# A change to a kernel

A Trainium2 kernel in raw Bass. Each change is traced through the code before it is run; then its result is given, and at the end why.

## The inputs

From the reference program:

~~~python
D_MODEL = 1024
BATCH = 1
SEQ = 1024
DEPTH = 2
DEC_BATCH = 8
DEC_SEQ = 8
PAST_LEN = 8192
PAGE_SIZE = 128
N_EVEN = (DEPTH + 1) // 2
N_ODD = DEPTH // 2
HG_HEADS = 4
HG_KDIM = 128
HG_VDIM = D_MODEL // 2 // HG_HEADS
HG_QDIM = HG_HEADS * HG_KDIM
HG_WIDTH = HG_HEADS * HG_VDIM
MLA_HEADS = 4
QK_NOPE = 128
QK_ROPE = 64
V_HEAD = 128
Q_LORA = 384
KV_LORA = 256
LAT_DIM = KV_LORA + QK_ROPE
MLA_WIDTH = MLA_HEADS * V_HEAD
MLA_SCALE = (QK_NOPE + QK_ROPE) ** -0.5
ROPE_THETA = 10000.0
Q_BLOCK = 128
NEG_BIG = -1e30
TINY = 1e-30
GLA_HEADS = 4
GLA_KEY = D_MODEL // 2
GLA_VAL = D_MODEL
GLA_HK = GLA_KEY // GLA_HEADS
GLA_HV = GLA_VAL // GLA_HEADS
GATE_RANK = 16
GATE_TAU = 16.0
D_FF = 4 * D_MODEL
CHUNK = 64
EPS = 1e-6
EVEN_SPLIT = [HG_QDIM, HG_QDIM, HG_WIDTH, HG_WIDTH, Q_LORA, KV_LORA, QK_ROPE]
EVEN_COLS = sum(EVEN_SPLIT)
ODD_SPLIT = [GLA_KEY, GLA_KEY, GLA_VAL, GLA_VAL, GATE_RANK]
ODD_COLS = sum(ODD_SPLIT)
kernel_name = 'hybrid_hgrn2_mla_gla_decode_step'
~~~

The reference program's inputs, by name, type and shape:

~~~text
x_prompt: float32 [1, 1024, 1024]
x_sample: float32 [8, 8, 1024]
cache_mla: float32 [1, 640, 128, 320]
state_hgrn: float32 [1, 8, 4, 128, 128]
state_gla: float32 [1, 8, 4, 128, 256]
page_table: int32 [8, 64]
norm_mix: float32 [2, 1024]
norm_mlp: float32 [2, 1024]
norm_final: float32 [1024]
w_in_even: float32 [1, 1024, 2752]
lower_bounds: float32 [1, 512]
hgrn_norm: float32 [1, 128]
q_norm: float32 [1, 384]
w_uq: float32 [1, 384, 768]
kv_norm: float32 [1, 256]
w_uk: float32 [1, 4, 256, 128]
w_uv: float32 [1, 4, 256, 128]
w_out_even: float32 [1, 1024, 1024]
w_in_odd: float32 [1, 1024, 3088]
w_alpha2: float32 [1, 16, 512]
b_alpha: float32 [1, 512]
gla_norm: float32 [1, 256]
w_out_odd: float32 [1, 1024, 1024]
w_up: float32 [2, 1024, 4096]
w_down: float32 [2, 4096, 1024]
~~~

## The kernel

This version passes the check below. Parts that the changes do not touch are left out, as marked.

~~~python
import math
from contextlib import ExitStack
import numpy as np
import concourse.bass as bass
from concourse import mybir
F32 = mybir.dt.float32
F32R = mybir.dt.float32r
I32 = mybir.dt.int32
ACT = mybir.ActivationFunctionType
ALU = mybir.AluOpType
AX = mybir.AxisListType
P = 128
D = 1024
KD = D // P
SEQ = 1024
NB, TS = 8, 8
NS = NB * TS
T = SEQ + NS
HEADS = 4
# ... lines 20 to 24 left out
Q_LORA, KV_LORA, ROPE = 384, 256, 64
LAT = KV_LORA + ROPE
PAGES = 64
# ... lines 28 to 33 left out
LEVELS = [1, 2, 4, 8, 16, 32, 64]
Z_Q, Z_F, Z_I, Z_G, Z_CQ, Z_CKV, Z_KR = 0, 512, 1024, 1536, 2048, 2432, 2688
# ... lines 36 to 40 left out
class Stage:
# ... lines 42 to 49 left out
    def sb(self, name, shape, dt=F32):
        return self.stack.enter_context(self.nc.sbuf_tensor(f"{self.name}_{name}", shape, dt))
# ... lines 52 to 55 left out
    def ps(self, name, shape, dt=F32):
        return self.stack.enter_context(self.nc.psum_tensor(f"{self.name}_{name}", shape, dt))
    def sem(self, name):
        self.sems.append(self.nc.alloc_semaphore(f"{self.name}_{name}"))
        return self.sems[-1]
    def carried(self, name):
        return self.nc.alloc_semaphore(f"{self.name}_{name}")
    def take_over(self, sems):
        self.sems += sems
# ... lines 65 to 68 left out
def mm3(pe, out, w_hi, w_lo, x_hi, x_lo, first, last, onto=False):
# ... lines 70 to 80 left out
        const_in, filled = s.sem("const_in"), s.sem("filled")
        K.first_in, K.x_in = s.carried("first_in"), [s.carried(f"x_in{k}") for k in range(KD)]
# ... lines 83 to 161 left out
    def __init__(self, s, K, sq, own=None):
        self.K, self.sq, self.own = K, sq, own
# ... lines 164 to 194 left out
        self.K, self.sq = K, sq
# ... lines 196 to 248 left out
    for step in range(KD + LAG):
# ... lines 250 to 268 left out
def mlp_stage(nc, K, name, norm, w_up, w_down, following):
    PAIRS, HALF = FF // (2 * P), T // 2
    C = HALF // 2
    N = len(PRODUCTS)
    at = {p: n for n, p in enumerate(PRODUCTS)}
    BLOCKS, GROUPS = PAIRS // 2, KD // 2
    UNITS = BLOCKS * GROUPS
# ... lines 276 to 282 left out
    STEPS_UP = len(UP)
    DOWN = [(v, p) for v in range(UNITS) for p in PRODUCTS]
    STEPS = STEPS_UP + len(DOWN)
# ... lines 286 to 292 left out
    with Stage(nc, name) as s:
# ... lines 294 to 353 left out
        def slot(i):
            if i < STEPS_UP:
                return slot_of_cut(cut(i))
            k = (i - STEPS_UP) % SLOTS_DOWN
            return [w[:, k // 2, (k % 2) * 2 * P:(k % 2 + 1) * 2 * P].rearrange("p (k n) -> p k n", n=P) for w in (w_hi, w_lo)]
# ... lines 359 to 391 left out
        FIRST_FORMS = {1: (0, 0), 2: (1, 0), 3: (1, 1), B12: (0, 1)}
# ... lines 393 to 902 left out
def even_stage(nc, K, M, following):
    GROUPS = [("q", i) for i in range(HEADS)] + [("cq", i) for i in range(3)] + [("ckv", i) for i in range(2)] + [("kr", 0)]
# ... lines 905 to 914 left out
    with Stage(nc, "even") as s:
# ... lines 916 to 932 left out
        M.z_stored = [16 * len(STORED[i::2]) for i in range(2)]
# ... lines 934 to 940 left out
        LATENTS = dict(q=(0, 3, Q_LORA, norm_q), kv=(3, 2, KV_LORA, norm_kv))
# ... lines 942 to 978 left out
        def _(act):
# ... lines 980 to 988 left out
            def squares(n, name):
                slot, count, _, _ = LATENTS[name]
# ... lines 991 to 1032 left out
        def _(dve):
# ... lines 1034 to 1063 left out
            def normalise(n, name):
                slot, count, _, weight = LATENTS[name]
# ... lines 1066 to 1126 left out
def latent_stage(nc, K, M):
# ... lines 1128 to 1147 left out
    with Stage(nc, "latent") as s:
# ... lines 1149 to 1154 left out
        ring = [s.ps(f"bank{i}", [P, 512]) for i in range(RB)]
        filled, read_act, read_dve = s.sem("filled"), s.sem("read_act"), s.sem("read_dve")
# ... lines 1157 to 1160 left out
        hq, logf, hk, sig = (K.xT[:, i, :] for i in (M.HQ, M.LOGF, M.HK, M.SIG))
        block = s.block()
        x_rot = [M.qpe[:, 0, :], M.qpe[:, 1, :], M.kpe]
        def bank_of(name):
            return ring[at[name] % RB]
# ... lines 1166 to 1187 left out
        def _(pe):
# ... lines 1189 to 1211 left out
            for n in range(8):
                h, side = n // 2, n % 2
# ... lines 1214 to 1295 left out
        def _(dve):
# ... lines 1297 to 1319 left out
            def mix_gate():
                dve.wait_ge(sig_made, 2)
                dve.wait_ge(lb_made, 6)
                dve.tensor_scalar(logf, logf, M.lb[:, 4, 0:1], M.lb[:, 3, 0:1], ALU.mult, ALU.add).then_inc(f_mixed, 1)
                dve.wait_ge(f_mixed, 1)
                dve.tensor_scalar(logf, logf, TINY, None, ALU.max).then_inc(f_clamped, 1)
# ... lines 1326 to 1335 left out
            for name, reader in USES[NC:]:
                if reader == "D" and name[0] == "rot":
                    turn(name)
                elif reader == "D":
                    copies(dve, lambda o, x: dve.tensor_copy(o, x), name, read_dve)
                if name == ("q", 0, 0):
                    lower_bounds()
                if name == ("v", 6):
# ... lines 1344 to 1349 stand in the diff
    HALF = 512
    SUM_AT = 6
# ... lines 1352 to 1355 left out
    with Stage(nc, "pattn") as s:
# ... lines 1357 to 1361 left out
        S = [s.ps(f"S{i}", [P, SEQ]) for i in range(2)]
        PT = s.ps("PT", [P, 8, P])
        O = [s.ps(f"O{i}", [P, 512]) for i in range(2)]
        q_swapped = s.sem("q_swapped")
# ... lines 1366 to 1371 stand in the diff
        table_in, index_made, starts_in, q_silu, clamped = (s.sem(n) for n in (
            "table_in", "index_made", "starts_in", "q_silu", "clamped"))
        page_in = [s.sem(f"page_in{i}") for i in range(M.AHEAD)]
        block = s.block()
        @block.sync
        def _(sp):
            sp.dma_start(pages[:], K.page_table.broadcast_to([P, NB * PAGES])).then_inc(table_in, 16)
            sp.dma_start(unit[:], K.c_unit).then_inc(table_in, 16)
# ... lines 1380 to 1385 stand in the diff
            sp.wait_ge(rows_out, 32)
        @block.gpsimd
        def _(pool):
            parts = M.index.shape[1] * P // pages.shape[1] // 8
            pool.wait_ge(table_in, 32)
# ... lines 1391 to 1395 left out
            for g in range(M.AHEAD):
                pool.indirect_dma_start(M.lat[:, g, :], None, cached_rows(K),
                                        bass.IndirectOffsetOnAxis(ap=M.index[:, g:g + 1], axis=0)).then_inc(page_in[g], 16)
            hq = K.xT[:, M.HQ, :]
            pool.tensor_tensor(hq, hq, K.xT[:, M.SIG, :], ALU.mult).then_inc(q_silu, 1)
# ... lines 1401 to 1405 left out
        def _(dve):
# ... lines 1407 to 1429 left out
            def running_sum():
                logf = K.xT[:, M.LOGF, :]
                dve.wait_ge(starts_in, 16)
                dve.tensor_scalar(logf, logf, 0.0, None, ALU.min).then_inc(clamped, 1)
                dve.wait_ge(clamped, 1)
                dve.tensor_tensor_scan(K.xT[:, M.HB, :], K.xT[:, 7, :], logf, 0.0, ALU.mult, ALU.add)
# ... lines 1436 to 1478 left out
        def _(pe):
            def score(n):
# ... lines 1481 to 1490 left out
                for c, (k0, kn) in enumerate(chunks):
                    side = own if not wide(n) else c
# ... lines 1493 to 1529 left out
def even_mix_stage(nc, K, M):
    Q = HEADS * TS
    GR, BL = 4, 4
    STEPS = NB * PAGES // (GR * BL)
    PER = STEPS // NB
# ... lines 1535 to 1542 stand in the diff
    C = SEQ // P
    L, LS, UC = len(LEVELS) + 1, 4, 4
    SLOTS = 2 * STEPS // HEADS
    LEAD = 4
# ... lines 1547 to 1566 left out
        for step in range(STEPS):
# ... lines 1568 to 1581 left out
            copied_at[name] = copies[reader]
    def sigmoids_at(step):
# ... lines 1584 to 1592 stand in the diff
        nm_new = s.sb("nm_new", [Q, NB])
        newmask = p[0:Q, :].rearrange("q (b t) -> q b t", b=NB)
        sn = pT[0:Q, :, :].rearrange("q n t -> q (n t)").rearrange("q (b t) -> q b t", b=NB)
        hq, logf, hk, hb, soft, q_dec = (K.xT[:, i, :] for i in (M.HQ, M.LOGF, M.HK, M.HB, 4, 5))
        x = [K.xT[:, 6, :], K.xT[:, 7, :]]
        gate_sig, ho = x
        dec = s.sb("dec", [P, 2, T])
        sq, rstd = dec[:, 0, :], dec[:, 1, :]
        vg = s.sb("vg", [P, T])
        k_tok, v_tok = s.sb("k_tok", [P, C + 1, P]), s.sb("v_tok", [P, C + 1, P])
# ... lines 1603 to 1608 stand in the diff
        KB = [s.ps(f"KB{i}", [P, 512]) for i in range(KT)]
# ... lines 1610 to 1616 stand in the diff
        scored, gm_made, topped, expd, rescaled = (s.sem(n) for n in ("scored", "gm_made", "topped", "expd", "rescaled"))
        valued, gathered = s.sem("valued"), s.sem("gathered")
        sn_made, sn_masked, sn_topped, nm_made, pn_made = (s.sem(n) for n in (
            "sn_made", "sn_masked", "sn_topped", "nm_made", "pn_made"))
        h_const, h_norm, f_in, q_in, v_in, gate_in, s0_in = (s.sem(n) for n in (
            "h_const", "h_norm", "f_in", "q_in", "v_in", "gate_in", "s0_in"))
        ho_stored, s0_stored, state_stored, row_back = (s.sem(n) for n in ("ho_stored", "s0_stored", "state_stored", "row_back"))
# ... lines 1624 to 1626 left out
        q_silu, q_ready, logged, clamped, b_made, k_diff, expb_out, k_decay = (s.sem(n) for n in (
            "q_silu", "q_ready", "logged", "clamped", "b_made", "k_diff", "expb_out", "k_decay"))
        q_dec_made, k_dec_made, diffed, decayed, x_made, paired, a_out = (s.sem(n) for n in (
            "q_dec_made", "k_dec_made", "diffed", "decayed", "x_made", "paired", "a_out"))
        s_made, h_valued, h_o_out, rstd_out, own_made, us_out = (s.sem(n) for n in (
            "s_made", "h_valued", "h_o_out", "rstd_out", "own_made", "us_out"))
        gate_made, normed, final, last_made = (s.sem(n) for n in ("gate_made", "normed", "final", "last_made"))
        s.take_over(M.o_stored)
        block = s.block()
        def row(base, h):
            return slice(base + h * P, base + (h + 1) * P)
# ... lines 1638 to 1643 left out
        def ring_slot(i):
            return M.lat[:, i, :] if i < M.AHEAD else lat[:, i - M.AHEAD, :]
        def latents(step, j):
# ... lines 1647 to 1652 stand in the diff
            kind, h, n = name if len(name) == 3 else (*name, 0)
            if kind == "U":
                return s_made, C * h + UC * n + UC
            if kind == "S":
                return us_out, 2 * h + n + 1
# ... lines 1658 to 1698 stand in the diff
            sp.wait_ge(diffed, 7 * HEADS)
            sp.wait_ge(ho_stored, 16 * (HEADS - 1))
            for h in range(HEADS - 1):
                sp.dma_start(K.xT[:, h, :], K.mix[row(0, h), :]).then_inc(row_back, 16)
            for h, free in enumerate((None, None, (h_valued, 2 * HEADS), (gate_made, HEADS))):
                if free is not None:
                    sp.wait_ge(*free)
                sp.dma_start(K.xT[:, 3 + h, 0:SEQ], K.mix[row(4 * P, h), 0:SEQ]).then_inc(row_back, 16)
            store_s0(HEADS - 1)
            sp.wait_ge(state_stored, 16 * HEADS)
            sp.wait_ge(s0_stored, 16 * HEADS)
            sp.wait_ge(row_back, 16 * (2 * HEADS - 1))
        @block.gpsimd
        def _(pool):
            with nc.allow_non_contiguous_dma(reason="norm weights, once"):
                pool.dma_start(w_norm[:], K.hgrn_norm[0].rearrange("(c p) -> p c", p=P)).then_inc(h_norm, 16)
            def fetch(step):
                for j in range(GR):
                    g = step * GR + j
                    pool.indirect_dma_start(ring_slot(g % RING), None, cached_rows(K),
                                            bass.IndirectOffsetOnAxis(ap=index[:, g:g + 1], axis=0)).then_inc(lat_in[g % RING], 16)
# ... lines 1720 to 1747 left out
            def slot(n):
                for h in range(HEADS):
                    own_slot = n + LEAD - SLOTS * h
                    if own_slot == -1 and h:
                        prepare_q(h)
                    if 4 <= own_slot <= 10:
                        difference(h, own_slot - 4)
                    if own_slot == 11:
                        own_values(h)
                    if own_slot == 14:
                        gate_silu(h)
# ... lines 1759 to 1773 left out
        def _(pe):
            def bank(name):
                if at[name] >= KT:
                    pe.wait_ge(*emptied(USES[at[name] - KT][0]))
# ... lines 1778 to 1805 stand in the diff
                pe.wait_ge(expd, step + 1)
                for n in range(BL):
                    end = pe.transpose(b[:, n * P:(n + 1) * P], p[:, n * P:(n + 1) * P], K.ident[:])
# ... lines 1809 to 1814 stand in the diff
                    if 2 * (step + 1) == SLOTS * h + 16 - LEAD:
                        pe.wait_ge(h_o_out, h + 1)
                    if h and 2 * (step + 1) == SLOTS * h + 4 - LEAD:
                        pe.wait_ge(a_out, L * h + 1)
# ... lines 1819 to 1888 left out
            def slot(n):
                for h in range(HEADS):
                    own_slot = n + LEAD - SLOTS * h
                    if own_slot == first_level_at(h):
                        level(h, 0)
                    if 7 <= own_slot <= 13:
                        level(h, own_slot - 6)
                    if own_slot == VALUES_AT:
                        pe.wait_ge(v_in, 16 * h + 16)
                        turn_tokens(h, "v", vg)
                    if own_slot == 9:
                        pe.wait_ge(k_dec_made, h + 1)
                        turn_tokens(h, "d", soft)
                    if own_slot == 11:
                        chunk_states(h, 0)
                    if own_slot == 13:
                        chunk_states(h, 1)
                    if own_slot == 15:
                        head_values(h)
                    if own_slot == 17:
                        head_end(h)
            for b in range(NB):
                for c, w in ((0, P), (1, P), (2, ROPE)):
                    k = M.ckv_new[:, c, :] if c < 2 else M.kpe_new[0:ROPE, :]
                    end = pe.matmul(S[0:Q, b * NS:(b + 1) * NS], M.qs[0:w, c, b, :, :].rearrange("p h t -> p (h t)"), k,
                                    start=(c == 0), stop=(c == 2))
# ... lines 1915 to 1921 stand in the diff
                score(step)
                slot(2 * step)
                if step:
                    turn_p(step - 1)
                if later:
# ... lines 1927 to 1934 left out
            turn_p(STEPS - 1)
            value(STEPS - 1)
        @block.scalar
        def _(act):
            def copy_keys(step, u):
# ... lines 1940 to 1946 stand in the diff
                    act.wait_ge(*filled(("p", step - 1)))
                sums = den if step % PER == 0 else gsum
                act.activation(p[:], S[:], ACT.Exp, bias=nm[:, step:step + 1], scale=SCALE,
# ... lines 1950 to 1953 left out
            def copy_p(step):
# ... lines 1955 to 1959 left out
                act.activation(pT[:].rearrange("p n q -> p (n q)"), bank_of(("p", step))[:], ACT.Copy).then_inc(read_act, 1)
            def sigmoids(h):
                if h:
                    act.wait_ge(f_in, 16 * h)
                if h:
                    act.wait_ge(x_made, 7 * h)
# ... lines 1966 to 2028 left out
            def slot(n):
                for h in range(HEADS):
                    own_slot = n + LEAD - SLOTS * h
                    if own_slot == 16:
                        head_out(h)
                    if own_slot == 14:
                        gate_sigmoid(h)
                    if own_slot == 1 and h:
                        log_gate(h)
                    if own_slot == 4:
                        decay_forms(h)
                    if own_slot == 5:
                        key_decay(h)
                    if own_slot == VALUES_AT:
                        copy_values(h)
                    if own_slot == 9:
                        copy_decayed_keys(h)
                    if 5 <= own_slot <= 11:
                        decays(h, own_slot - 5)
                for h in range(HEADS):
                    own_slot = n + LEAD - SLOTS * h
                    if own_slot == 17:
                        mean_logs(h)
                    if own_slot == 18:
                        root(h)
            def shift(form, to, chunk, frm):
                act.activation(q[to:to + ROPE, form, :, :],
                               M.qs[frm:frm + ROPE, chunk, :, :, :].rearrange("p b h t -> p b (h t)"), ACT.Copy).then_inc(q_made, 1)
            def after_copies(n):
                for h in range(1, HEADS):
                    if n + LEAD - SLOTS * h == -2:
                        sigmoids(h)
            shift(2, 0, 2, 0)
            shift(3, ROPE, 0, 0)
            shift(4, 0, 0, ROPE)
# ... lines 2064 to 2069 stand in the diff
                slot(n)
            for b in range(NB):
# ... lines 2072 to 2076 left out
            for step in range(STEPS):
                later = step + 1 < STEPS
# ... lines 2079 to 2092 left out
                slot(2 * step + 1)
            copy_p(STEPS - 1)
        @block.vector
        def _(dve):
            def copy_keys(step, u):
# ... lines 2098 to 2104 stand in the diff
                out = m if step % PER == 0 else gm
                dve.tensor_reduce(out[:, col], S[:], AX.X, ALU.max).then_inc(gm_made, 1)
                dve.wait_ge(gm_made, step + 1)
                if step % PER == 0:
                    dve.tensor_scalar(nm[:, col], m[:, col], -SCALE, None, ALU.mult).then_inc(topped, 1)
                else:
                    dve.tensor_tensor(m[:, col], m[:, before], gm[:, col], ALU.max)
                    dve.tensor_scalar(nm[:, col], gm[:, col], m[:, before], -SCALE, ALU.max, ALU.mult).then_inc(topped, 1)
            def gather(step):
                col, before = slice(step, step + 1), slice(step - 1, step)
# ... lines 2115 to 2125 left out
            def mix_gate(h):
                dve.wait_ge(f_sig, h)
                dve.tensor_scalar(logf, logf, lb[:, 4, h:h + 1], lb[:, 3, h:h + 1], ALU.mult, ALU.add).then_inc(f_mixed, 1)
                dve.wait_ge(f_mixed, h)
# ... lines 2130 to 2139 stand in the diff
                dve.tensor_tensor_scan(hb, starts[:], logf, 0.0, ALU.mult, ALU.add).then_inc(b_made, 1)
            def to_chunk_end(h):
                if h:
                    dve.wait_ge(b_made, h)
# ... lines 2144 to 2149 left out
            def decayed_queries(h):
# ... lines 2151 to 2156 left out
                dve.tensor_tensor(q_dec, hq, q_dec, ALU.mult).then_inc(q_dec_made, 1)
# ... lines 2158 to 2196 left out
            def states(h, n):
# ... lines 2198 to 2202 left out
                for c in range(n * UC, n * UC + UC):
# ... lines 2204 to 2210 left out
                    end.then_inc(s_made, 1)
            def sample_states(h):
                dve.wait_ge(h_valued, 2 * h + 2)
                for j in range(2):
                    dve.wait_ge(*filled(("S", h, j)))
# ... lines 2216 to 2221 left out
                    end.then_inc(us_out, 1)
            def normalise(h):
                dve.wait_ge(rstd_out, h + 1)
                dve.wait_ge(h_o_out, h + 1)
                dve.scalar_tensor_tensor(out=ho, in0=ho, scalar=w_norm[:, 0:1], in1=rstd, op0=ALU.mult, op1=ALU.mult
                                         ).then_inc(normed, 1)
            def apply_gate(h):
# ... lines 2229 to 2243 stand in the diff
                        decayed_queries(h)
                    if own_slot == 6:
                        decayed_keys(h)
                    if own_slot == (4 if h else 7):
                        keep(h, 0)
                    if 8 <= own_slot <= 14:
                        keep(h, own_slot - 7)
                    if 6 <= own_slot <= 12:
                        scale(h, own_slot - 6)
                    if own_slot == 18:
                        normalise(h)
                for h in range(HEADS):
                    if n + LEAD - SLOTS * h == 19:
                        apply_gate(h)
            def bank_slot(n):
                for h in range(HEADS):
                    own_slot = n + LEAD - SLOTS * h
                    if own_slot == 11:
                        states(h, 0)
                    if own_slot == 13:
                        states(h, 1)
# ... lines 2265 to 2271 stand in the diff
                dve.wait_ge(fold_made, n - 1)
                dve.tensor_tensor(fold[:], fold[:], K.ident[:, n * Q:(n + 1) * Q], ALU.add).then_inc(fold_made, 1)
            for u in DVE_UNITS:
                copy_keys(0, u)
            dve.wait_ge(mask_in, 16)
            dve.wait_ge(sn_made, 1)
            dve.tensor_tensor(sn, S[0:Q, :].rearrange("p (b t) -> p b t", b=NB), newmask, ALU.add).then_inc(sn_masked, 1)
# ... lines 2279 to 2289 left out
            for step in range(STEPS):
                later = step + 1 < STEPS
                slot(2 * step)
                maxima(step)
                if later:
                    copy_keys(step + 1, 1)
                if step:
# ... lines 2297 to 2305 stand in the diff
    GROUPS = [("R", 0), ("R", 1), ("A", 0), ("R", 2), ("R", 3), ("R", 4)]
    for h in range(HEADS):
# ... lines 2308 to 2316 left out
    FORMS = len(LEVELS) + 2
    K_DEC, Q_DEC = len(LEVELS), len(LEVELS) + 1
    LS = 4
# ... lines 2320 to 2337 left out
    with Stage(nc, "odd") as s:
# ... lines 2339 to 2358 left out
        gate_in, starts_in, logit_made, biased = (s.sem(n) for n in ("gate_in", "starts_in", "logit_made", "biased"))
        abs_out, sig_out, soft_out, log_sig, clamped, b_made = (s.sem(n) for n in (
# ... lines 2361 to 2371 left out
        def form(h, n):
# ... lines 2373 to 2486 left out
        def _(dve):
# ... lines 2488 to 2528 left out
            def scale(h, n):
# ... lines 2530 to 2536 left out
                if n == Q_DEC:
                    C = SEQ // P
# ... lines 2539 to 2635 left out
def gla_stage(nc, K, G):
    VC = 2
    V = VC * P
    C = SEQ // P
    L, LS = len(LEVELS) + 1, 4
    ITEMS, FB, RB = L + 1, G.FB, 5
    QW = 32
    K_DEC, Q_DEC = len(LEVELS), len(LEVELS) + 1
    UC = 512 // V
    SLOTS = L
# ... lines 2646 to 2684 left out
    with Stage(nc, "gla") as s:
# ... lines 2686 to 2692 left out
        state, s0 = s.sb("state", [P, C, V]), s.sb("s0", [P, 2, NB, V])
# ... lines 2694 to 2696 left out
        HB, PB = s.ps("HB", [P, C, P]), s.ps("PB", [P, 512])
        ring = [s.ps(f"R{i}", [P, 512]) for i in range(RB)]
        pair = [PB[0:NS, 0:NS], PB[0:NS, NS:2 * NS]]
        f_in = [s.sem(f"f_in{i}") for i in range(FB)]
        norm_in, cleared, own4_made = s.sem("norm_in"), s.sem("cleared"), s.sem("own4_made")
        k_in, v_in, q_in, gate_in, s0_in = (s.sem(n) for n in ("k_in", "v_in", "q_in", "gate_in", "s0_in"))
        filled, read_act, read_dve = s.sem("filled"), s.sem("read_act"), s.sem("read_dve")
        paired, a_out, s_made, o_read, o_summed, own_made, us_made = (s.sem(n) for n in (
            "paired", "a_out", "s_made", "o_read", "o_summed", "own_made", "us_made"))
        rstd_out, gate_made, normed, final = (s.sem(n) for n in ("rstd_out", "gate_made", "normed", "final"))
        state_stored = s.sem("state_stored")
        s0_stored, last_gate_in = [s.sem(f"s0_stored{i}") for i in range(2)], s.sem("last_gate_in")
# ... lines 2709 to 2713 left out
        def bank_of(name):
            return ring[at[name] % RB]
# ... lines 2716 to 2792 left out
        def _(pool):
# ... lines 2794 to 2814 left out
            def store_state(h):
                pool.wait_ge(s_made, C * h + C)
                pool.dma_start(K.gla_prompt[h, :, :], state[:, C - 1, :]).then_inc(state_stored, 16)
            def store_s0(h):
                pool.wait_ge(us_made, 4 * h + 4)
                pool.dma_start(K.gla_sample[:, h, :, :].rearrange("b k v -> k b v"), s0[:, h % 2, :, :]).then_inc(s0_stored[h % 2], 16)
# ... lines 2821 to 2954 left out
        def _(act):
            def value_out(h, part):
                vc, side = part // 2, part % 2
# ... lines 2958 to 2974 left out
            def copy_keys(h):
                for g in range(3):
                    wait_filled(act, ("k", h, g))
                    if h and g == 2:
                        wait_filled(act, ("S", h - 1, 3))
                    b = bank_of(("k", h, g))
                    if g < 2:
                        act.activation(k_tok[:, 4 * g:4 * g + 4, :].rearrange("p c k -> p (c k)"), b[:], ACT.Copy
                                       ).then_inc(read_act, 1)
                    else:
                        act.activation(k_tok[0:NS, C, :], b[0:NS, 0:P], ACT.Copy).then_inc(read_act, 1)
# ... lines 2986 to 3117 left out
def even_out_stage(nc, K, M, following):
    N, GR = KD, 4
    Q = HEADS * TS
# ... lines 3121 to 3128 left out
        last = s.sb("last", [NB, 2, P + Q])
# ... lines 3130 to 3347 left out
def odd_out_stage(nc, K, G, following):
    N, VC, LAST = KD, 2, 6
    V = VC * P
    with Stage(nc, "oddout") as s:
# ... lines 3352 to 3361 left out
        o_summed, mean_made, logged, rstd_out, normed, final = (s.sem(n) for n in (
# ... lines 3363 to 3503 left out
def first_mixers(nc, K, between, following):
    with ExitStack() as stack:
        M = Kit()
        def keep(on, name, shape, dt=F32):
            return on.enter_context(nc.sbuf_tensor(f"mla_{name}", shape, dt))
# ... lines 3509 to 3515 stand in the diff
        with ExitStack() as prompt:
# ... lines 3517 to 3519 left out
            even_stage(nc, K, M, between)
# ... lines 3521 to 3526 left out
        Q, M.PER = HEADS * TS, PAGES // 16
        M.fold, M.acc = keep(stack, "fold", [P, Q]), keep(stack, "acc", [P, NB, KV_LORA])
        M.m, M.den = keep(stack, "m", [P, NB * M.PER]), keep(stack, "den", [P, NB * M.PER])
        M.pn, M.m_new, M.den_new = keep(stack, "pn", [Q, NB, NS]), keep(stack, "m_new", [Q, NB]), keep(stack, "den_new", [Q, NB])
        even_mix_stage(nc, K, M)
        even_out_stage(nc, K, M, following)
def second_mixer(nc, K, between, following):
    with ExitStack() as stack:
        G = Kit()
        def keep(name, shape, dt=F32):
# ... lines 3537 to 3540 left out
        L = len(LEVELS) + 1
# ... lines 3542 to 3549 left out
        def keep(name, shape, dt=F32):
            return stack.enter_context(nc.sbuf_tensor(name, shape, dt))
        K.xT = keep("xT", [P, KD, T])
        K.ident, K.ones = keep("ident", [P, P]), keep("ones", [P, P])
        K.norms, K.eps = keep("norms", [P, 4, KD]), keep("eps", [P, 1])
        K.first, K.acc = keep("first", [P, KD * P]), keep("acc", [P, T])
# ... lines 3556 to 3565 left out
def constants():
    f = np.float32
    pos = np.concatenate([np.arange(SEQ)] + [PAGES * P + np.arange(TS)] * NB)
    inv = (ROPE_THETA ** (-np.arange(ROPE // 2) / (ROPE // 2))).astype(f)
    ang = (pos.astype(f)[None, :] * inv[:, None]).astype(np.float64)
    cos = np.tile(np.cos(ang), (4, 1)).astype(f)
    sin = np.tile(np.concatenate([-np.sin(ang), np.sin(ang)]), (2, 1)).astype(f)
    rot = np.zeros((P, P), f)
    rot[np.arange(P) ^ (ROPE // 2), np.arange(P)] = 1
    i = np.arange(P)
    s, t = i[:, None], i[None, :]
    causal = np.where(t <= s, 0, NEG).astype(f)
    tok, row = np.arange(NS), np.arange(HEADS * TS)
    seen = ((tok[None, None, :] // TS == np.arange(NB)[None, :, None])
            & (tok[None, None, :] % TS <= (row % TS)[:, None, None]))
    pairs = [s == t] + [(s // (2 * m) == t // (2 * m)) & (s % (2 * m) < m) & (t % (2 * m) >= m) for m in LEVELS]
    starts = np.ones((P, T), f)
    starts[:, 0:SEQ:P] = 0
    starts[:, SEQ::TS] = 0
    return dict(c_ident=np.eye(P, dtype=f), c_cos=cos, c_sin=sin, c_rot=rot, c_causal=causal,
                c_newmask=np.where(seen, 0, NEG).astype(f), c_levels=np.stack(pairs, 1).astype(np.int32),
                c_starts=starts, c_own=(tok[:, None] // TS == np.arange(NB)[None, :]).astype(f),
                c_unit=(i % 32).astype(f)[:, None])
def turned_tokens(x_prompt, x_sample):
    rows = np.concatenate([x_prompt[0], x_sample.reshape(NS, D)])
# ... lines 3591 to 3596 stand in the diff
               gla_state_sample=(1, NB, HEADS, P, 2 * P))
def bind(nc, a, o):
# ... lines 3599 to 3604 stand in the diff
    K.w_up, K.w_down, K.w_uq, K.w_uk, K.w_uv = a["w_up"], a["w_down"], a["w_uq"], a["w_uk"], a["w_uv"]
    K.q_norm, K.kv_norm, K.hgrn_norm, K.gla_norm = a["q_norm"], a["kv_norm"], a["hgrn_norm"], a["gla_norm"]
    K.lower_bounds, K.w_alpha2, K.b_alpha = a["lower_bounds"], a["w_alpha2"], a["b_alpha"]
    K.c_ident, K.c_cos, K.c_sin, K.c_rot, K.c_causal = a["c_ident"], a["c_cos"], a["c_sin"], a["c_rot"], a["c_causal"]
    K.c_newmask, K.c_levels, K.c_starts, K.c_own = a["c_newmask"], a["c_levels"], a["c_starts"], a["c_own"]
    K.c_unit = a["c_unit"]
    K.x_turned, K.c_norms = a["x_turned"], a["c_norms"]
    K.z = nc.dram_tensor("projections", [Z_ROWS, T], F32, kind="Internal").ap()
    K.mix = nc.dram_tensor("mixed", [D, T], F32, kind="Internal").ap()
    K.forms = nc.dram_tensor("forms", [HEADS, len(LEVELS) + 2, P, T], F32, kind="Internal").ap()
    K.hidden = nc.dram_tensor("hidden", [len(PRODUCTS), FF // (2 * P), P, T // 2], F32, kind="Internal").ap()
    K.x_save = nc.dram_tensor("residual", [P, KD, T], F32, kind="Internal").ap()
    K.y_prompt, K.y_sample = o["y_prompt"][0], o["y_sample"].rearrange("b t d -> (b t) d")
    K.rows_prompt = o["mla_rows_prompt"][0, 0]
    K.rows_sample = o["mla_rows_sample"][0].rearrange("b t c -> (b t) c")
    K.hgrn_prompt, K.hgrn_sample = o["hgrn_state_prompt"][0, 0], o["hgrn_state_sample"][0]
    K.gla_prompt, K.gla_sample = o["gla_state_prompt"][0, 0], o["gla_state_sample"][0]
    return K
def kernel(**inputs):
    import concourse.bacc as bacc
# ... lines 3625 to 3631 stand in the diff
    o = {n: nc.dram_tensor(f"out_{n}", shape, F32, kind="ExternalOutput").ap() for n, shape in OUTPUTS.items()}
    program(nc, bind(nc, a, o))
    result = run_bass_kernel_spmd(nc, [arrays], core_ids=[0]).results[0]
    return tuple(result[f"out_{n}"] for n in OUTPUTS)
~~~

## The check

Each version is built for the chip and then run in the instruction-level simulator with its race detector on. The run must end, and the outputs must be finite and agree with the reference within bounds. A version can fail by a data race, a semaphore race, a deadlock, NaN or inf, wrong values, a read of memory that it has not written, or a refusal by the build. The simulator fills memory that was never written with NaN and refuses most reads of bytes that still belong to an earlier tile.

## Change 1, to the kernel above

~~~diff
--- before.py
+++ after.py
@@ -1344,6 +1344,13 @@
                     mix_gate()
 def cached_rows(K):
     return K.cache.rearrange("g (u r) c -> (g u) (r c)", r=4)
+def ask_for_keys(sp, K, M, pages, step):
+    for n, j in enumerate(M.COME):
+        for i in range(4):
+            c = step * 16 + 4 * j + i
+            page = sp.value_load(pages[0:1, c:c + 1], min_val=0, max_val=K.cache_turned.shape[0] - 1)
+            sp.dma_start(M.kd[:, step % 2, 4 * n + i, :],
+                         K.cache_turned[bass.ds(page, 1), :, :].rearrange("a p c -> p (a c)")).then_inc(M.kd_in[step % 2], 16)
 def prompt_attention_stage(nc, K, M):
     TILES = [(h, qt) for h in range(HEADS) for qt in (range(8) if h % 2 == 0 else range(7, -1, -1))]
     N = len(TILES)
@@ -1366,6 +1373,8 @@
         scored, masked, topped, ntopped = s.sem("scored"), s.sem("masked"), s.sem("topped"), s.sem("ntopped")
         expd, inverted, p_ready, turned = s.sem("expd"), s.sem("inverted"), s.sem("p_ready"), s.sem("turned")
         out_lo, out_hi, valued, o_out = s.sem("out_lo"), s.sem("out_hi"), s.sem("valued"), s.sem("o_out")
+        M.kd = nc.alloc_sbuf_tensor_at("mla_kd", [P, 2, 4 * len(M.COME), LAT], F32, offset=219104)
+        M.kd_in = [s.carried("kd_in0"), s.carried("kd_in1")]
         stored = M.o_stored = [s.carried("stored0"), s.carried("stored1")]
         rows_out = s.sem("rows_out")
         pages, unit = s.sb("pages", [P, NB * PAGES], I32), s.sb("unit", [P, 1])
@@ -1380,6 +1389,9 @@
             sp.dma_start(K.xT[:, 7, :], K.c_starts).then_inc(starts_in, 16)
             sp.dma_start(K.rows_prompt.rearrange("(i p) c -> p i c", p=P), M.rows[:]).then_inc(rows_out, 16)
             sp.dma_start(K.rows_sample, M.rows_new[:]).then_inc(rows_out, 16)
+            sp.wait_ge(table_in, 32)
+            for step in range(2):
+                ask_for_keys(sp, K, M, pages, step)
             for h in range(HEADS):
                 sp.wait_ge(o_out, 8 * h + 8)
                 sp.dma_start(K.mix[512 + h * P:512 + (h + 1) * P, 0:SEQ], o[:, h % 2, :]).then_inc(stored[h % 2], 16)
@@ -1535,8 +1547,9 @@
     GROUPS = STEPS * GR
     RING = 12
     KT = 4
-    UNITS = 10
-    ACT_UNITS, DVE_UNITS = (0, 2, 4, 5, 7, 8, 9), (1, 3, 6)
+    COME, NCOME = M.COME, len(M.COME)
+    UNITS = 8
+    ACT_UNITS, DVE_UNITS = (0, 2, 4, 5, 6, 7), (1, 3)
     FORMS = (0, 1, 2, 2, 3, 4)
     ROWF = BL * LAT
     place = [(n % 2) * 2 + n // 2 for n in range(BL)]
@@ -1584,9 +1597,10 @@
         return any(2 * step + LEAD - SLOTS * h == 14 for h in range(HEADS))
     with Stage(nc, "mix") as s:
         lat = s.sb("lat", [P, RING - M.AHEAD, ROWF])
-        keys = s.sb("keys", [P, UNITS, 512])
+        keys = s.sb("keys", [P, 3 * 5 * 256])
+        kd = M.kd
         index = M.index
-        q = s.sb("q", [P, 6, NB, Q])
+        q = s.sb("q", [P, 7, NB, Q])
         fold, acc, m, den, pn, m_new, den_new = M.fold, M.acc, M.m, M.den, M.pn, M.m_new, M.den_new
         p, pT = s.sb("p", [P, 512]), s.sb("pT", [P, BL, P])
         gm, nm, alpha, gsum = (s.sb(n, [P, STEPS]) for n in ("gm", "nm", "alpha", "gsum"))
@@ -1603,6 +1617,7 @@
         a = s.sb("a", [P, C + 1, P])
         state, s0 = s.sb("state", [P, C, P]), s.sb("s0", [P, NB, P])
         v_own = s.sb("v_own", [NS, NB, P])
+        pages = nc.alloc_sbuf_tensor_at("mix_pages", [P, NB * P], I32, offset=nc.sbuf_base - 4 * NB * P)[NS:NS + 1, 0:NB * PAGES]
         levels, starts, own = s.sb("levels", [P, L, P], I32), s.sb("starts", [P, T]), s.sb("own", [NS, NB])
         last_dec = s.sb("last_dec", [P, C + NB])
         w_norm, lb = s.sb("w_norm", [P, 1]), M.lb
@@ -1610,7 +1625,9 @@
         S, O, HB = s.ps("S", [P, 512]), s.ps("O", [P, 512]), s.ps("HB", [P, C, P])
         pair = [O[0:NS, 256:256 + NS], O[0:NS, 256 + NS:256 + 2 * NS]]
         o_sample = O[:, 256 + 2 * NS:256 + 3 * NS]
-        mask_in = s.sem("mask_in")
+        mask_in, table_in = s.sem("mask_in"), s.sem("table_in")
+        kd_in = M.kd_in
+        s.take_over(kd_in)
         lat_in = [s.sem(f"lat_in{i}") for i in range(RING)]
         q_made, fold_made = s.sem("q_made"), s.sem("fold_made")
         turned, read_act, read_dve = s.sem("turned"), s.sem("read_act"), s.sem("read_dve")
@@ -1647,6 +1664,12 @@
             return ring_slot((step * GR + j) % RING)
         def bank_of(name):
             return KB[at[name] % KT]
+        def unit_width(u):
+            return 512 if u < 7 else 256
+        def wait_rows(pe, step, j):
+            g = step * GR + j
+            if g >= M.AHEAD:
+                pe.wait_ge(lat_in[g % RING], 16 * (g // RING + (g % RING >= M.AHEAD)))
         def filled(name):
             return turned, at[name] + 1
         def emptied(name):
@@ -1658,41 +1681,69 @@
             return (read_dve if kind == "k" and n in DVE_UNITS else read_act), copied_at[name]
         @block.sync
         def _(sp):
+            def fetch_keys(step):
+                sp.wait_ge(scored, step - 1)
+                ask_for_keys(sp, K, M, pages, step)
+            def store_s0(h):
+                sp.wait_ge(us_out, 2 * h + 2)
+                sp.dma_start(K.hgrn_sample[:, h, :, :].rearrange("b k v -> k b v"), s0[:]).then_inc(s0_stored, 16)
+            def store_o(h):
+                sp.wait_ge(final, h + 1)
+                sp.dma_start(K.mix[row(0, h), :], ho).then_inc(ho_stored, 16)
+            def next_state(h):
+                store_s0(h - 1)
+                sp.wait_ge(s0_stored, 16 * h)
+                sp.dma_start(s0[:], K.state_hgrn[0][:, h, :, :].rearrange("b k v -> k b v")).then_inc(s0_in, 16)
+            def next_gate(h):
+                if h:
+                    sp.wait_ge(b_made, h)
+                sp.dma_start(logf, K.z[row(Z_F, h + 1), :]).then_inc(f_in, 16)
+            def next_value(h):
+                store_o(h - 1)
+                sp.dma_start(vg[:], K.z[row(Z_I, h), :]).then_inc(v_in, 16)
+            def output_gate(h):
+                sp.wait_ge(*filled(("v", h, 2)))
+                sp.dma_start(vg[:], K.z[row(Z_G, h), :]).then_inc(gate_in, 16)
+            def next_query(h):
+                sp.wait_ge(x_made, 7 * h + 7)
+                sp.wait_ge(paired, L * h + 1)
+                sp.wait_ge(q_dec_made, h + 1)
+                sp.dma_start(hq, K.z[row(Z_Q, h + 1), :]).then_inc(q_in, 16)
+            def store_state(h):
+                sp.wait_ge(s_made, C * h + C)
+                sp.dma_start(K.hgrn_prompt[h, :, :], state[:, C - 1, :]).then_inc(state_stored, 16)
+            def slot(n):
+                for h in range(HEADS):
+                    own_slot = n + LEAD - SLOTS * h
+                    if own_slot == 1 and h:
+                        next_state(h)
+                    if own_slot == 2 and h + 1 < HEADS:
+                        next_gate(h)
+                    if own_slot == 2 and h:
+                        next_value(h)
+                    if own_slot == 5:
+                        output_gate(h)
+                    if own_slot == 12 and h + 1 < HEADS:
+                        next_query(h)
+                    if own_slot == 14:
+                        store_state(h)
+            sp.dma_start(pages, K.page_table).then_inc(table_in, 16)
             sp.dma_start(newmask, K.c_newmask).then_inc(mask_in, 16)
             sp.dma_start(starts[:], K.c_starts).then_inc(h_const, 16)
+            sp.wait_ge(table_in, 16)
             sp.dma_start(levels[:], K.c_levels).then_inc(h_const, 16)
             sp.dma_start(own[:], K.c_own).then_inc(h_const, 16)
             sp.dma_start(vg[:], K.z[row(Z_I, 0), :]).then_inc(v_in, 16)
             for i in range(2):
                 sp.wait_ge(M.o_stored[i], 16 * HEADS // 2)
             sp.dma_start(s0[:], K.state_hgrn[0][:, 0, :, :].rearrange("b k v -> k b v")).then_inc(s0_in, 16)
-            def store_s0(h):
-                sp.wait_ge(us_out, 2 * h + 2)
-                sp.dma_start(K.hgrn_sample[:, h, :, :].rearrange("b k v -> k b v"), s0[:]).then_inc(s0_stored, 16)
-            def store_o(h):
-                sp.wait_ge(final, h + 1)
-                sp.dma_start(K.mix[row(0, h), :], ho).then_inc(ho_stored, 16)
-            for h in range(HEADS):
-                if h:
-                    store_s0(h - 1)
-                    sp.wait_ge(s0_stored, 16 * h)
-                    sp.dma_start(s0[:], K.state_hgrn[0][:, h, :, :].rearrange("b k v -> k b v")).then_inc(s0_in, 16)
-                if h + 1 < HEADS:
-                    if h:
-                        sp.wait_ge(b_made, h)
-                    sp.dma_start(logf, K.z[row(Z_F, h + 1), :]).then_inc(f_in, 16)
-                if h:
-                    store_o(h - 1)
-                    sp.dma_start(vg[:], K.z[row(Z_I, h), :]).then_inc(v_in, 16)
-                sp.wait_ge(*filled(("v", h, 2)))
-                sp.dma_start(vg[:], K.z[row(Z_G, h), :]).then_inc(gate_in, 16)
-                if h + 1 < HEADS:
-                    sp.wait_ge(x_made, 7 * h + 7)
-                    sp.wait_ge(paired, L * h + 1)
-                    sp.wait_ge(q_dec_made, h + 1)
-                    sp.dma_start(hq, K.z[row(Z_Q, h + 1), :]).then_inc(q_in, 16)
-                sp.wait_ge(s_made, C * h + C)
-                sp.dma_start(K.hgrn_prompt[h, :, :], state[:, C - 1, :]).then_inc(state_stored, 16)
+            for n in range(-LEAD, 0):
+                slot(n)
+            for step in range(STEPS):
+                slot(2 * step)
+                if step + 2 < STEPS:
+                    fetch_keys(step + 2)
+                slot(2 * step + 1)
             sp.wait_ge(x_made, 7 * HEADS)
             sp.wait_ge(paired, L * HEADS)
             sp.wait_ge(*filled(("d", HEADS - 1, 2)))
@@ -1778,28 +1829,36 @@
                 return bank_of(name)
             def turn_keys(step, u):
                 b = bank(("k", step, u))
-                side, part_of = u // 5, u % 5
-                if part_of == 0:
-                    for j in (2 * side, 2 * side + 1):
-                        g = step * GR + j
-                        if g >= M.AHEAD:
-                            pe.wait_ge(lat_in[g % RING], 16 * (g // RING + (g % RING >= M.AHEAD)))
-                for i in range(4):
+                if u == 0:
+                    wait_rows(pe, step, 0)
+                    wait_rows(pe, step, 1)
+                if u == 5:
+                    wait_rows(pe, step, 2)
+                for i in range(unit_width(u) // P):
+                    j, part_of = (i // 2, u) if u < 5 else (2, 2 * (u - 5) + i // 2)
                     col = (i % 2) * 2 * LAT + part_of * P
-                    end = pe.transpose(b[:, i * P:(i + 1) * P], latents(step, 2 * side + i // 2)[:, col:col + P], K.ident[:])
+                    end = pe.transpose(b[:, i * P:(i + 1) * P], latents(step, j)[:, col:col + P], K.ident[:])
                 end.then_inc(turned, 1)
             def score(step):
                 b = step // PER
                 pe.wait_ge(*emptied(("k", step, ACT_UNITS[-1])))
                 pe.wait_ge(*emptied(("k", step, DVE_UNITS[-1])))
+                pe.wait_ge(kd_in[step % 2], 64 * NCOME * (step // 2 + 1))
                 if step:
                     pe.wait_ge(expd, step)
                 for f, part_of in enumerate(FORMS):
-                    odd = f // 3
+                    odd, c = f // 3, f % 3
                     for j in range(GR):
-                        end = pe.matmul(S[j * Q:(j + 1) * Q, odd * 256:(odd + 1) * 256], q[:, f, b, :],
-                                        keys[:, 5 * (j // 2) + part_of, (j % 2) * 256:(j % 2) * 256 + 256],
-                                        start=(f == 0), stop=(f == len(FORMS) - 1))
+                        out = S[j * Q:(j + 1) * Q, odd * 256:(odd + 1) * 256]
+                        if j in COME:
+                            n = COME.index(j)
+                            col = c * P + (odd * 64 if c < 2 else 0)
+                            turned_in = kd[:, step % 2, 4 * n:4 * n + 4, col:col + 64]
+                            end = pe.matmul(out.rearrange("q (r g u) -> q r g u", r=2, u=32), q[:, 6 if f == 5 else c, b, :],
+                                            turned_in.rearrange("p g (r u) -> p r g u", u=32), start=(f == 0), stop=(f == len(FORMS) - 1))
+                        else:
+                            col = part_of * 512 + j * 256 if j < 2 else 5 * 512 + part_of * 256
+                            end = pe.matmul(out, q[:, f, b, :], keys[:, col:col + 256], start=(f == 0), stop=(f == len(FORMS) - 1))
                 end.then_inc(scored, 1)
             def turn_p(step):
                 b = bank(("p", step))
@@ -1809,6 +1868,8 @@
                 end.then_inc(turned, 1)
             def value(step):
                 pe.wait_ge(*emptied(("p", step)))
+                for j in COME:
+                    wait_rows(pe, step, j)
                 if step:
                     pe.wait_ge(gathered, step)
                 for h in range(HEADS):
@@ -1915,7 +1976,7 @@
             end.then_inc(sn_made, 1)
             for u in range(UNITS):
                 turn_keys(0, u)
-            pe.wait_ge(q_made, 9)
+            pe.wait_ge(q_made, 11)
             pe.wait_ge(sn_masked, 1)
             for step in range(STEPS):
                 later = step + 1 < STEPS
@@ -1940,7 +2001,8 @@
                 act.wait_ge(*filled(("k", step, u)))
                 if step:
                     act.wait_ge(scored, step)
-                act.activation(keys[:, u, :], bank_of(("k", step, u))[:], ACT.Copy).then_inc(read_act, 1)
+                w = unit_width(u)
+                act.activation(keys[:, u * 512:u * 512 + w], bank_of(("k", step, u))[:, 0:w], ACT.Copy).then_inc(read_act, 1)
             def exponentials(step):
                 act.wait_ge(topped, step + 1)
                 if step:
@@ -2064,6 +2126,7 @@
             shift(4, ROPE, 1, 0)
             shift(5, 0, 1, ROPE)
             shift(5, ROPE, 2, ROPE)
+            shift(6, ROPE, 2, ROPE)
             for u in ACT_UNITS:
                 copy_keys(0, u)
             for n in range(-2 - LEAD, -LEAD):
@@ -2098,7 +2161,8 @@
                 dve.wait_ge(*filled(("k", step, u)))
                 if step:
                     dve.wait_ge(scored, step)
-                dve.tensor_copy(keys[:, u, :], bank_of(("k", step, u))[:]).then_inc(read_dve, 1)
+                w = unit_width(u)
+                dve.tensor_copy(keys[:, u * 512:u * 512 + w], bank_of(("k", step, u))[:, 0:w]).then_inc(read_dve, 1)
             def maxima(step):
                 col, before = slice(step, step + 1), slice(step - 1, step)
                 dve.wait_ge(scored, step + 1)
@@ -2130,10 +2194,9 @@
                 dve.tensor_scalar(logf, logf, TINY, None, ALU.max).then_inc(f_clamped, 1)
                 dve.wait_ge(k_sig, h)
                 dve.tensor_scalar(hk, hk, lb[:, 4, h:h + 1], None, ALU.mult).then_inc(k_ready, 1)
-            def running_sum(h, between):
+            def running_sum(h):
                 dve.wait_ge(logged, h)
                 dve.tensor_scalar(logf, logf, 0.0, None, ALU.min).then_inc(clamped, 1)
-                between()
                 dve.wait_ge(clamped, h)
                 dve.wait_ge(diffed, 7 * h)
                 dve.wait_ge(expb_out, h)
@@ -2229,15 +2292,13 @@
                 dve.wait_ge(gate_made, h + 1)
                 dve.wait_ge(normed, h + 1)
                 dve.tensor_tensor(ho, ho, vg[:], ALU.mult).then_inc(final, 1)
-            def has_running_sum(n):
-                return any(n + LEAD - SLOTS * h == 3 for h in range(1, HEADS))
-            def slot(n, last_keys=None):
+            def slot(n):
                 for h in range(HEADS):
                     own_slot = n + LEAD - SLOTS * h
                     if own_slot == -1 and h:
                         mix_gate(h)
                     if own_slot == 3 and h:
-                        running_sum(h, last_keys)
+                        running_sum(h)
                     if own_slot == 4:
                         to_chunk_end(h)
                     if own_slot == 5:
@@ -2265,7 +2326,8 @@
                     if own_slot == 17:
                         sample_states(h)
             dve.memset(q[ROPE:P, 2, :, :], 0.0).then_inc(q_made, 1)
-            dve.memset(q[0:ROPE, 3, :, :], 0.0).then_inc(q_made, 1)
+            for form in (3, 6):
+                dve.memset(q[0:ROPE, form, :, :], 0.0).then_inc(q_made, 1)
             dve.tensor_copy(q[:, 0:2, :, :], M.qs[:, 0:2, :, :, :].rearrange("p c b h t -> p c b (h t)")).then_inc(q_made, 1)
             dve.tensor_tensor(fold[:], K.ident[:, 0:Q], K.ident[:, Q:2 * Q], ALU.add).then_inc(fold_made, 1)
             for n in (2, 3):
@@ -2297,9 +2359,7 @@
                     gather(step - 1)
                 if later:
                     copy_keys(step + 1, 3)
-                slot(2 * step + 1, lambda: copy_keys(step + 1, 6))
-                if later and not has_running_sum(2 * step + 1):
-                    copy_keys(step + 1, 6)
+                slot(2 * step + 1)
                 bank_slot(2 * step + 1)
             gather(STEPS - 1)
 def odd_stage(nc, K, G, following):
@@ -3509,7 +3569,7 @@
         M.wuv, M.rows_new = keep(stack, "wuv", [P, 2, HEADS, P]), keep(stack, "rows_new", [NS, LAT])
         M.ckv_new, M.kpe_new = keep(stack, "ckv_new", [P, 2, NS]), keep(stack, "kpe_new", [P, NS])
         M.qs = keep(stack, "qs", [P, 3, NB, HEADS, TS])
-        M.AHEAD = 4
+        M.AHEAD, M.COME = 4, (3,)
         M.HQ, M.LOGF, M.HK, M.HB, M.SIG = 0, 1, 2, 3, 6
         M.lb = keep(stack, "lb", [P, 5, HEADS])
         M.lat, M.index = keep(stack, "lat", [P, M.AHEAD, 4 * LAT]), keep(stack, "index", [P, NB * PAGES // 4], I32)
@@ -3591,6 +3651,12 @@
     return rows.reshape(T, KD, P).transpose(2, 1, 0)
 def norm_columns(norm_mix, norm_mlp):
     return np.stack([norm_mix[0], norm_mlp[0], norm_mix[1], norm_mlp[1]]).reshape(4, KD, P).transpose(2, 0, 1)
+def turned_pages(cache):
+    pages = cache[0].reshape(-1, 32, 2, 2, LAT).transpose(0, 4, 3, 2, 1).reshape(-1, LAT, P)
+    out = np.empty((pages.shape[0], P, LAT), cache.dtype)
+    out[:, :, 0:P], out[:, :, P:2 * P] = pages[:, 0:P], pages[:, P:2 * P]
+    out[:, 0:ROPE, 2 * P:], out[:, ROPE:P, 2 * P:] = pages[:, 2 * P:LAT, 0:64], pages[:, 2 * P:LAT, 64:P]
+    return out
 OUTPUTS = dict(y_prompt=(1, SEQ, D), y_sample=(NB, TS, D), mla_rows_prompt=(1, 1, SEQ, LAT),
                mla_rows_sample=(1, NB, TS, LAT), hgrn_state_prompt=(1, 1, HEADS, P, P),
                hgrn_state_sample=(1, NB, HEADS, P, P), gla_state_prompt=(1, 1, HEADS, P, 2 * P),
@@ -3599,6 +3665,7 @@
     K = Kit()
     K.x_prompt, K.x_sample = a["x_prompt"][0], a["x_sample"].rearrange("b t d -> (b t) d")
     K.cache, K.page_table = a["cache_mla"][0], a["page_table"].rearrange("(a b) p -> a (b p)", a=1)
+    K.cache_turned = a["cache_turned"]
     K.state_hgrn, K.state_gla = a["state_hgrn"], a["state_gla"]
     K.norm_mix, K.norm_mlp, K.norm_final = a["norm_mix"], a["norm_mlp"], a["norm_final"]
     K.w_in_even, K.w_out_even, K.w_in_odd, K.w_out_odd = a["w_in_even"], a["w_out_even"], a["w_in_odd"], a["w_out_odd"]
@@ -3625,7 +3692,7 @@
     from concourse.bass_utils import run_bass_kernel_spmd
     nc = bacc.Bacc("TRN2", target_bir_lowering=False, num_devices=1)
     arrays = {f"in_{n}": np.ascontiguousarray(x) for n, x in {
-        **inputs, **constants(), "x_turned": turned_tokens(inputs["x_prompt"], inputs["x_sample"]),
+        **inputs, **constants(), "cache_turned": turned_pages(inputs["cache_mla"]), "x_turned": turned_tokens(inputs["x_prompt"], inputs["x_sample"]),
         "c_norms": norm_columns(inputs["norm_mix"], inputs["norm_mlp"])}.items()}
     a = {n[3:]: nc.dram_tensor(n, x.shape, mybir.dt.from_np(x.dtype), kind="ExternalInput").ap()
          for n, x in arrays.items()}
~~~

### Trace

1. Hunks in order.
 - `ask_for_keys`: the SP queue loads a page number into a register and copies one turned page to `M.kd[:, step % 2, 4n+i, :]`, adding 16 to `M.kd_in[step % 2]`.
 - Prompt attention: fixed-address `M.kd`, two carried semaphores, steps 0 and 1 requested.
 - Constants: `COME` is (3,), `UNITS` 10→8, ACT units (0,2,4,5,6,7), DVE units (1,3).
 - Mix buffers: `keys` becomes [P,3840], `q` gets form 6, `pages` lies over the upper partitions of `v_own`. `table_in` is new and `kd_in` is taken over.
 - Helpers `unit_width` and `wait_rows`.
 - The SP program is cut into slots with `fetch_keys` between.
 - PE: `turn_keys`, `score`, extra waits in `value`, `q_made` 9→11.
 - ACT and DVE: copy widths, one shift, one memset, unit 6 leaves DVE, `running_sum` loses its callback.
 - Host: `turned_pages`, binding, input array.

2. Page layout. Does a turned page hold the tokens in score order? `reshape(-1, 32, 2, 2, LAT)` gives token = 4u+2a+b. `transpose(0, 4, 3, 2, 1)` makes the column b*64+a*32+u. Features 0..127 land in columns 0..127 and features 128..255 in 128..255. The rope features go to 256..319, b=0 on partitions 0..63 and b=1 on 64..127. All 128x320 values of `np.empty` are assigned.

3. Score order. The old path puts transpose i%2 (tokens 0,1 or 2,3) at column (i%2)*128 + partition, inside half `odd`. With partition 32g+u the token is 2r+odd. The new output `"q (r g u) -> q r g u"` is r*128+g*32+u, and the source `"p g (r u) -> p r g u"` reads r*32+u of page g. Both shapes are [.,2,4,32]. With odd=1, c=1 the column is 192: b=1, chunk 1, correct. At c=2 the column is 256 and the query form chooses the half.

4. Query forms. f=0,1,2 use forms 0,1,2; f=3,4 use 0,1; f=5 uses 6. Form 6 receives `shift(6, ROPE, 2, ROPE)` above and the memset of `q[0:ROPE, form]` below. This is the rope source that `shift(5, ROPE, 2, ROPE)` also uses. So the zeros cancel the even keys, and form 2's upper zeros cancel the odd ones. Increments: DVE 1+2+1=4, ACT 7, total 11, matching `pe.wait_ge(q_made, 11)`.

5. Accumulation. Does a missing start on odd=1 matter? Group j owns quadrant j of bank S. The f=0 start clears the whole bank in that quadrant. f=3 finds clear bits in columns 256..511 and overwrites. The Trainium skill's PSUM page states this rule, and the j=3 branch keeps the same starts. Its operands are SBUF sources, the moving one with three free dims, and a PSUM destination, which is legal.

6. Key units. u=0..4: four transposes, groups 0 and 1, part u, columns u*512. u=5: group 2 parts 0,1 at 2560. u=6: parts 2,3 at 3072. u=7: part 4, two transposes, 256 wide, ending at 3840. Score reads `part_of*512 + j*256` or `2560 + part_of*256`; part 4 gives 3584..3840. The copies use the same width, so no stale bank column is read.

7. Which units are awaited? ACT's last is 7 and DVE's last is 3. The two waits cover both queues if each copies in ascending order. DVE shows 1 then 3. The ACT loop, the PE turning loop and the build of `USES` are left out, so whether they cope with eight units is not visible.

8. Row arrival. Group 3 is no longer transposed, so who waits for its rows? `value` calls `wait_rows(pe, step, 3)`. For step 0, g=3 < 4, no wait, as before. Step 1: g=7, 16*(0+1)=16. Step 3: g=15, slot 3, 16*(1+0)=16. Step 31: g=127, slot 7, 16*(10+1)=176. Group 2 is awaited at u=5, before its first transpose. The refill guard before the call of `fetch` is left out; values were already a last reader of these rows.

9. `kd` handshake. Step 0 puts 64 on `kd_in[0]`, and step 2 is asked only after `scored` >= 1, that is after score(0), which itself waited for 64. Score(2) waits for 128; score(31) waits for 64*16=1024 on `kd_in[1]`. No later increment can fill an earlier wait, which is the hazard of a shared DMA semaphore named by the Trainium skill's DMA page. The same `scored` wait orders the overwrite after the reads of that half.

10. SP order against deadlock. SLOTS=16, LEAD=4. At `slot(2s)` keys through s+1 are asked; at `slot(2s+1)` through s+2.
 - Head 0: next_gate at n=-2, output_gate at n=1, next_query at n=8, store_state at n=10.
 - Head 1: next_state at n=13 needs `us_out` 2, from DVE own slot 17 of head 0, also n=13. Next_gate at n=14 needs `b_made` 1 from DVE n=15, step 7; keys through step 8 are asked. Next_value needs `final` 1, also n=15.
 - output_gate(1) at n=17 has keys through step 10, so PE may run to slot 21, own slot 9; `VALUES_AT` is not printed, but it would have to exceed 9 to block.
 - next_query(1) at n=24 needs scale at the same slot. Head 3's store_state at n=58 lies below 64.
 The relative order of the SP transfers equals the old one, and every old wait is present.

11. `running_sum` without the callback: `clamped` is still awaited before the scan. Nothing else hung on the callback but unit 6, now an ACT unit.

12. `pages` in mix. `v_own` is NB*P*4=4096 bytes, and the offset `nc.sbuf_base - 4096` is its start if the base is the next free byte. Row 64 lies outside `v_own`'s 64 partitions. The table DMA fills 512 ints before `sp.wait_ge(table_in, 16)` and any register load. In the earlier stage, `table_in` 32 covers both transfers.

13. Space. `kd` is 2*4*320*4=10240 bytes, 219104..229344, under 229376. Printed tensors live in mix: globals 34816+1024+132+4096+4352=44420; kit 30288+10688=40976. Mix has lat 40960, keys 15360, q 7168, p/pT 4096, statistics 544, dec 8704, vg 4352, tokens 9216, a 4608, state/s0/v_own 12288, levels/starts/own/last_dec/w_norm 8548. That sums to 115844. Total 201240; with 16384 of descriptor scratch below, 217624, about 1.4 KiB under `kd`. Padding of a few small tensors does not use that. The scratch's position is not printed, and attention's total cannot be formed.

14. The page copy: `bass.ds(page, 1)` with `"a p c -> p (a c)"` merges a size-one dim; the shape [P,320] matches. All 128 pages requested per run take c up to 31*16+15=511, inside the table.

15. Weighing. No printed line produces a race, a hang or a wrong value. The riskiest new access is the overwrite of a `kd` half by step+2, closed by `sp.wait_ge(scored, step - 1)` and the PE wait on `kd_in`. What remains is the fixed placement of `kd` in SBUF and the unseen unit schedule. The forecast is a pass.

Verdict before the run: it passes the check (chance of passing: 77 in 100).

### Result

The version failed with a data race.

~~~text
RaceCondition: Single-core race (core 0)
WRITE(mix_pages_4334) without proper synchronization with prior op READ(pattn_o) that updates pattn_stored1 to 32, but this WRITE only waited on pattn_stored1 >= 16 since its last clear or decrement (8 increments before that are not counted). Both are SDMA packets (numbered per (queue, engine) ring, over the whole run, in the order their producers registered them): prior is packets on HWDGE queue of SP (qSPDynamicHW) engines 0,1,2,3,4,5,6,7,8,9,10,11,12,13,14,15 (#70 on engine 0); current is packets on HWDGE queue of SP (qSPDynamicHW) engines 0 (#71 on engine 0): the two DMAs spray these bytes [cut]
Prior Instruction I-3032 :  SP DMACopy wait:S[pattn_o_out]>=32 out=[dt.float32@mixed_set+974848:[[1088, 128], [1, 1024]]] in=[dt.float32@pattn_o_set+1024:[[2048, 128], [1, 1024]]] queue=qSPDynamicHW mode=Copy oob_is_err=True cce_op=AluOpType.bypass single_packet=False ant_dge_precooked=True  update:S[pattn_stored1]+=16
Current Instruction I-4338 :  SP DMACopy out=[dt.int32@mix_pages_4334_set+65536:[[1024, 1], [1, 512]]] in=[dt.int32@in_page_table_set:[[512, 1], [1, 512]]] queue=qSPDynamicHW mode=Copy oob_is_err=True cce_op=AluOpType.bypass single_packet=False ant_dge_precooked=True  update:S[mix_table_in]+=16
~~~

## Trying a fix

The current instruction, I-4338, writes `mix_pages`; the prior, I-3032, still reads `pattn_o` for head 3's store, which brings `pattn_stored1` to 32. The write is covered only by a wait for 16. The message is cut after the spray note. `pages` lies over `v_own`, on bytes of `o`. Change 1 issues `sp.dma_start(pages, K.page_table)` first in mix, while both waits for 16 * HEADS // 2 = 32 on `M.o_stored` stand later, before `s0`. Sharing the SP queue does not order this write after that read: the page load rides engine 0 alone. A repair can put these waits before the page write. Smaller `keys` (-5120 bytes) and larger `q` (+1024) also move `levels` down 4096 bytes, onto the old `v_own`, likely near `o`; waits placed first cover that load as well.

~~~diff
--- before.py
+++ after.py
@@ -1728,4 +1728,6 @@
                     if own_slot == 14:
                         store_state(h)
+            for i in range(2):
+                sp.wait_ge(M.o_stored[i], 16 * HEADS // 2)
             sp.dma_start(pages, K.page_table).then_inc(table_in, 16)
             sp.dma_start(newmask, K.c_newmask).then_inc(mask_in, 16)
@@ -1735,6 +1737,4 @@
             sp.dma_start(own[:], K.c_own).then_inc(h_const, 16)
             sp.dma_start(vg[:], K.z[row(Z_I, 0), :]).then_inc(v_in, 16)
-            for i in range(2):
-                sp.wait_ge(M.o_stored[i], 16 * HEADS // 2)
             sp.dma_start(s0[:], K.state_hgrn[0][:, 0, :, :].rearrange("b k v -> k b v")).then_inc(s0_in, 16)
             for n in range(-LEAD, 0):
~~~

Both stores of each parity are complete before any SP load of mix is issued, so the page write and the shifted loads come after the reads of `o`. The stores were issued in the previous stage and need nothing from mix, so no wait cycle is added; counts and space stay as they were. What remains is a fault that the race hid: the unseen unit schedule, the slot order against `VALUES_AT`, or shifted buffers that another engine writes early. Chance of passing: 83 in 100.

The patched version passed the check.

The run confirms that the waits placed before the page load cure the reported race; the patched version was not run on a chip. The patch adds more order than that fault needs: `newmask`, `starts`, `levels`, `own` and the first `vg` load lose their overlap with the stores. That `levels` needed the cover is a guess at left-out allocations. Moving only the page load and its `table_in` wait below the old loop would be narrower and would order the reported pair. It would be enough if no load left above the loop covers bytes of `o`, and the printed lines do not settle that.

## Why change 1 failed

The Trainium skill's DMA page gives the rule: only a completion semaphore orders a DMA's write after another DMA's read across engines. Before the change `pages` did not exist, and `s0` was loaded after both store waits. By that page's swizzle, engine 8 reads partition 64, and the message puts the page load on engine 0. A chip could therefore be harmed: row 64 of head 3's block in `K.mix` could receive page numbers. Not run.

The trace in hindsight. Step 12 went wrong. It placed `pages` on the bytes of `v_own`, noted that row 64 lies outside its 64 partitions, checked `table_in`, and closed. It took bytes free within the mix stage as free in time, and never asked what the previous stage still had in flight there. Step 10 added that every old wait is present, without placing the new page load against those waits. Step 15 was then false in saying that no printed line produces a race, and it ranked the `kd` overwrite as the riskiest new access when the page load was the unguarded one.

The printed code gave the clue. `M.o_stored` is carried and taken over, its wait stands after the page load in the failing version, and `s0`, declared just before `v_own`, is loaded only after that wait. Attention's `o` holds two slots of 1024 floats, 8192 bytes, which is the size of `s0` and `v_own` together. The exact overlap could not be added up from the printed lines, but the carried stores and the unguarded load could be seen. The byte total in step 13 recounts correctly, but it tests space only, not lifetime.

To carry over. When a change adds an early DMA into memory reused from a previous stage, list the carried semaphores of DMAs still in flight and check that the new write stands after the waits for those whose bytes it may cover; sharing the SP queue does not order a write after a read that runs on another DMA engine.
